# Sequence model with convolution, recurrent mixing, forgetting attention, HGRN and feed-forward blocks

A Trainium2 kernel in Tile, and a series of changes to it. Each change is traced through the code, then its result is given.

The kernel runs a chain of blocks over 512 tokens and 1024 channels: `first`, `ffn`, `fox`, `ffn`, `hgrn`, `ffn`. Weights stream from DRAM on the SP queue into three `w` slots and are split into high and low float32r parts. PE then multiplies the parts into `mm` and `ax` PSUM tiles of four slots each. Evacuations on ScalarE and VectorE fill SBUF tiles whose slots are shared by tag through `self.bufs`, and generators such as `fox_pair` and `hgrn_head` are interleaved with the projections as side work. PE and SP keep written order through `manual_schedule`; order also comes from generated semaphores for overlapping accesses and from slot releases.

## The inputs

The reference program's inputs, by name, type and shape:

~~~text
x: float32 [1, 512, 1024]
c: float32 [1, 1024]
ada_w: float32 [1, 1024, 6144]
ada_b: float32 [1, 6144]
mix_pre_g: float32 [1, 1024]
mix_post_g: float32 [1, 1024]
w_in: float32 [1, 1024, 6152]
qk_conv_w: float32 [1, 4, 2048]
qk_conv_b: float32 [1, 2048]
igate_b: float32 [1, 4]
fgate_b: float32 [1, 4]
ml_norm_g: float32 [1, 1024]
cv_dw_w: float32 [1, 31, 1024]
cv_dw_b: float32 [1, 1024]
cv_ln_g: float32 [1, 1024]
cv_ln_b: float32 [1, 1024]
w_out: float32 [1, 2048, 1024]
ffn_pre_g: float32 [1, 1024]
ffn_post_g: float32 [1, 1024]
ffn_up: float32 [1, 1024, 5632]
ffn_conv_w: float32 [1, 3, 5632]
ffn_conv_b: float32 [1, 5632]
ffn_down: float32 [1, 2816, 1024]
fox_w_in_2: float32 [1, 1024, 3088]
fox_b_f_2: float32 [1, 16]
fox_w_out_2: float32 [1, 1024, 1024]
hgrn_w_in_2: float32 [1, 1024, 4096]
hgrn_lb_table_2: float32 [3, 1024]
hgrn_gnorm_2: float32 [1, 128]
hgrn_w_out_2: float32 [1, 1024, 1024]
ffn_w_in_2: float32 [2, 1024, 5632]
ffn_w_out_2: float32 [2, 2816, 1024]
norm_gains_2: float32 [2, 4, 1024]
~~~

## The kernel

This version passes the check below. Parts that the changes do not touch are left out, as marked.

~~~python
from contextlib import contextmanager
import numpy as np
import concourse.bass as bass
import concourse.tile as tile
from concourse import mybir
from concourse.masks import make_identity
F32 = mybir.dt.float32
F32R = mybir.dt.float32r
U8 = mybir.dt.uint8
AF = mybir.ActivationFunctionType
ALU = mybir.AluOpType
PSUM = bass.MemoryType.PSUM
T = 512
HALVES = (slice(0, 256), slice(256, 512))
D = 1024
KB = 8
NH = 4
CVK = 31
FFB = 22
CHUNKS = [(0, 8), (8, 7), (15, 7)]
FOXH = 16
EPS = 1e-6
_PCOLS = [
# ... lines 24 to 28 left out
PCOL = {}
# ... lines 30 to 33 left out
NP_ = _o
def cols(v):
    v = np.asarray(v)
    v = v.reshape(-1, v.shape[-1] // 128, 128)
    return np.ascontiguousarray(v.transpose(2, 0, 1)).reshape(128, -1)
def units(w, starts):
    kb = w.shape[0] // 128
    u = np.stack([w[:, s:s + 128].reshape(kb, 128, 128).transpose(1, 0, 2) for s in starts])
    return np.ascontiguousarray(u).reshape(len(starts), 128, kb * 128)
def units_tok(w, start):
    u = []
    for g in range(4):
        blk = w[:, start + g * 256:start + (g + 1) * 256].reshape(2, 4, 128, 256)
        u.append(blk.transpose(0, 2, 1, 3).reshape(2, 128, 1024))
    return np.ascontiguousarray(np.concatenate(u))
def seq(start, n):
    return [start + 128 * i for i in range(n)]
def layout(inp):
# ... lines 52 to 54 left out
    P = np.zeros((128, NP_), np.float32)
    def put(name, a):
        o, w = PCOL[name]
        P[:a.shape[0], o:o + w] = a
# ... lines 59 to 84 left out
    def ffn(tag, up, down, first, second):
        out["up" + tag] = units(up, [s for j in range(FFB) for s in (first + 128 * j, second + 128 * j)])
        for i, (c0, n) in enumerate(CHUNKS):
            out["dn%s%d" % (tag, i)] = units(down[c0 * 128:(c0 + n) * 128], seq(0, 8))
# ... lines 89 to 102 left out
class Weights:
    def __init__(self, k, names):
        self.k = k
        self.src = [(n, u) for n, order in names for u in order]
        self.raw = []
        self.done = self.taken = 0
        self.ready = []
    def load(self, upto):
        k = self.k
        while len(self.raw) < min(upto, len(self.src)):
            n, u = self.src[len(self.raw)]
            ap = k.A[n]
            t = k.wp.tile([128, 1024], F32, name="w", tag="w", bufs=k.bufs["w"])[:, 0:ap.shape[2]]
            k.nc.sync.dma_start(t, ap[u])
            self.raw.append(t)
    def split(self, upto):
        k, nc = self.k, self.k.nc
        while self.done < min(upto, len(self.src)):
# ... lines 121 to 123 left out
            wh = k.wp.tile([128, 1024], F32R, name="wh", tag="wh", bufs=k.bufs["wh"])[:, 0:size]
            nc.scalar.copy(wh, raw)
            wl = k.wp.tile([128, 1024], F32R, name="wl", tag="wl", bufs=k.bufs["wl"])[:, 0:size]
# ... lines 127 to 149 left out
    def __init__(self, tiles):
        self.tiles = tiles
    def __getitem__(self, at):
        return self.tiles[at[1] // 4][:, at[1] % 4 * 128:at[1] % 4 * 128 + 128]
class Out:
    def __init__(self, k):
        self.k, self.y, self.last = k, [None] * KB, {}
        self.ss = k.blk("ss")
    def square(self, m, hf):
        k = self.k
        c = slice(0, T) if hf is None else HALVES[hf]
        k.square_acc(self.ss[:, c], self.y[m][:, c], m == 0)
    def r(self, hf):
        return self.k.rms(self.ss[:, HALVES[hf]], D)
class Norm:
    def __init__(self, k, g, gn, name=None):
        self.k, self.g, self.gn, self.name = k, g, gn, name
        self.U, self.rb, self.n, self.done = [], {}, [0, 0], set()
        self.ss, self.last, self.box = None, {}, {"r": {}}
# ... lines 169 to 178 left out
    def upto(self, n, hf):
        while self.n[hf] < min(n, KB):
            self.block(self.n[hf], hf)
            self.n[hf] += 1
            if self.n[hf] == KB:
                self.k.sides.append(self.pre(hf))
# ... lines 185 to 205 left out
    def get(self, kb, hf):
        k = self.k
        while hf not in self.rb:
            k.slot()
        self.upto(kb + 2, hf)
        return self.U[kb]
    def finish(self):
        while len(self.done) < 2:
            self.k.slot()
        if self.name:
            self.k.dump(self.name, self.k.X)
class ModNorm:
    box = None
    def __init__(self, k, g, gain, shift):
        self.k, self.g, self.gain, self.shift = k, g, gain, shift
        self.U, self.rb, self.n, self.ss = [], {}, [0, 0], None
# ... lines 222 to 261 left out
    def finish(self):
        self.k.dump("x1", self.k.X)
class Final:
    def __init__(self, k, g):
        self.k, self.g = k, g
# ... lines 267 to 279 left out
class Kernel:
# ... lines 281 to 288 left out
    def dump(self, name, tiles):
        if self.dump_fn:
            self.dump_fn(self, name, tiles)
    def blk(self, tag, dt=F32, shape=None):
        return self.bp.tile(shape or [128, T], dt, name=tag, tag=tag, bufs=self.bufs[tag])
    def tmp(self, dt=F32, shape=None):
        return self.blk("t", dt, shape)
    def mm(self, shape=None):
        return self.pp.tile(shape or [128, T], F32, name="mm", tag="mm", bufs=4)
    def ax(self, shape=None):
        return self.pp.tile(shape or [128, T], F32, name="ax", tag="ax", bufs=4)
    def small(self, shape, dt=F32, tag="sm", bufs=6):
        return self.sp.tile(shape, dt, name=tag, tag=tag, bufs=bufs)
    def const(self, shape, name, dt=F32):
        return self.cp.tile(shape, dt, name=name, tag=name)
    def p(self, name, i=0, n=1):
        o, _ = PCOL[name]
        return self.par[:, o + i:o + i + n]
    def post(self, fn, lag=1):
        self.posts.append([lag, fn])
# ... lines 309 to 329 left out
    def side(self, gen):
        self.waiting.append(gen)
    def flush_posts(self):
        while self.posts:
            self.posts.pop(0)[1]()
    def drain(self):
        while self.sides or self.waiting:
            self.credit = 0.0
            self.slot()
        self.flush_posts()
# ... lines 340 to 371 left out
    def group(self, n, get, evacs, kb=KB, ahead=1):
        ws = [self.W.take(ahead=n - 1 + ahead if i == 0 else 0, load=i == 0) for i in range(n)]
        pss = [self.mm() for _ in range(n)]
        for k in range(kb):
            U = get(k)
# ... lines 377 to 382 left out
    def group_halves(self, norm, evacs, extra=None, tag="Q"):
# ... lines 384 to 387 left out
        for hf, c in enumerate(HALVES):
# ... lines 389 to 393 left out
            for e, (k, i) in enumerate(sorted(((k, i) for k in range(KB) for i in range(n)), key=key)):
                U = norm.get(k, hf)
# ... lines 396 to 419 left out
    def tail_all(self, get, out, evac, nxt):
        ws = [self.W.take(ahead=3 if i == 0 else 0, load=i == 0) for i in range(4)]
        F = []
        for hf, c in enumerate(HALVES):
            pss = {}
            def run(i, k):
                (wh, wl), U = ws[i], F[k]
                self.mm3(pss[i][:, c], (wh[:, k], wl[:, k]), (U[0][:, c], U[1][:, c]), k == 0, k == KB - 1)
            def end(i, hf=hf):
                self.post(lambda ps=pss[i]: evac(i, ps, hf), 0 if i == KB - 1 else 1)
# ... lines 430 to 451 left out
            self.sides.append(nxt.chain(out, hf))
    def col_sums(self, ps, ss, more=()):
        src, n = [ss, *more], ps.shape[1]
        for i, a in enumerate(src):
# ... lines 456 to 458 left out
    def rpow(self, v):
        r = self.small([128, v.shape[1]], tag="r")
        self.nc.gpsimd.tensor_tensor(r, v, self.neghalf[:, 0:v.shape[1]], op=ALU.pow)
        return r
    def bcast(self, r):
# ... lines 464 to 467 left out
        return ps
    def rms(self, ss, n, more=()):
        tbs = ss.shape[1] // 128
        ps = self.ax([128, tbs, 128])
# ... lines 472 to 474 left out
        return self.rpow(v)
    def square_acc(self, ss, src, first):
        nc = self.nc
        if first:
# ... lines 479 to 483 left out
    def hilo(self, src, tag, tag2=None):
        nc = self.nc
        hi, lo = self.blk(tag, F32R), self.blk(tag2 or tag, F32R)
        nc.scalar.copy(hi, src)
        self.V.tensor_sub(lo, src, hi.bitcast(F32))
        return hi, lo
# ... lines 490 to 505 left out
    def load_x(self):
        X = []
# ... lines 508 to 513 left out
    def rows_hilo(self, src, tag):
# ... lines 515 to 518 left out
        return hi, lo
    def row_bcast(self, rows, h):
        hi, lo = rows
        n = hi.shape[0]
# ... lines 523 to 527 left out
    def ada_load(self, j):
        raw = [self.blk("H") for _ in range(4)]
        for i in range(4):
            self.nc.sync.dma_start(raw[i], self.A["ada0"][j][:, i * 512:(i + 1) * 512])
        return raw
    def gemv(self, get, n):
        ps = self.ax([128, n])
        for k in range(KB):
            o = k % 4 * 32
            self.PE.matmul(ps[o:o + 32], self.cs[:, k:k + 1].to_broadcast([128, 32]), get(k), start=k < 4, stop=k >= 4)
        s = self.tmp(shape=[128, n])
        self.nc.scalar.copy(s, ps)
        return s
    def to_cols(self, s):
        n = s.shape[1] // 128
        ps = self.ax([128, n, 128])
        for i in range(n):
            self.PE.matmul(ps[:, i], s[:, i * 128:(i + 1) * 128], self.sel4.to_broadcast([128, 128]), start=i == 0, stop=i == n - 1)
        return ps
    def ada_part(self, m, i, tag, tag2):
        raws = []
        for k in range(KB):
            t = self.blk(tag)
            self.nc.sync.dma_start(t, self.A["ada1"][i][:, k * 512:(k + 1) * 512])
            raws.append(t)
        acc = self.blk(tag2)
# ... lines 554 to 561 left out
        def fin():
            ps = self.ax([128, 4, 128])
            self.col_sums(ps, acc)
            self.V.tensor_add(m[:, i * 4:(i + 1) * 4], ps[:, :, 0], self.p("ada_b", 16 + i * 4, 4))
        self.fill(work(), 500000)
        return fin
    def start(self):
        nc = self.nc
        wg = self.blk("wg", shape=[128, 64])
        nc.sync.dma_start(wg, self.A["wgate"])
        X = self.load_x()
        raws = [self.ada_load(0)]
        for n in (2, 3):
            self.W.load(n)
            raws.append(self.ada_load(n - 1))
        half_c = self.const([128, 8], "half_c")
        self.V.tensor_scalar(half_c, self.p("c", 0, 8), 0.5, None, op0=ALU.mult)
        th = self.const([128, 8], "thc")
        nc.scalar.activation(th, half_c, AF.Tanh)
        self.cs = self.const([128, 8], "cs")
        self.V.scalar_tensor_tensor(self.cs, th, 1.0, half_c, op0=ALU.add, op1=ALU.mult)
        for name in ("cv_dw_w", "ml_norm_g"):
            w = self.p(name, 0, PCOL[name][1])
            self.V.tensor_scalar(w, w, 0.5, None, op0=ALU.mult)
        wgh, wgl = self.blk("wgs", F32R, [128, 8, 8]), self.blk("wgs", F32R, [128, 8, 8])
        wgv = wg.rearrange("p (k n) -> p k n", n=8)
        nc.scalar.copy(wgh, wgv)
        self.V.tensor_sub(wgl, wgv, wgh.bitcast(F32))
        rows, ms, U = {}, {}, []
        def sums(j):
            if j < KB:
                rows[j] = self.gemv(lambda k: raws[j][k // 2][:, k % 2 * 256:k % 2 * 256 + 256], 256)
        def gain(j):
            ps = self.to_cols(rows.pop(j))
            m, gp = self.small([128, 2], tag="m0"), self.small([128, 1], tag="gp")
            self.V.tensor_tensor(m, ps[:, :, 0], self.p("ada_b", 0, 16).rearrange("p (i j) -> p i j", j=8)[:, :, j],
# ... lines 598 to 600 left out
        def mod(j):
            m, gp = ms[j]
            t, hi = self.tmp(), self.blk("U", F32R)
            nc.scalar.activation(hi, X[j], AF.Identity, scale=gp, bias=m[:, 0:1])
            nc.scalar.activation(t, X[j], AF.Identity, scale=gp, bias=m[:, 0:1])
            ms[j] = t, hi
        def low(j):
            t, hi = ms.pop(j)
            lo = self.blk("U", F32R)
            self.V.tensor_sub(lo, t, hi.bitcast(F32))
            U.append((hi, lo))
        def norm(j):
            if j < KB:
                self.V.tensor_mul(X[j], X[j], rb)
        ss = [self.blk("ss"), self.blk("ss"), self.tmp()]
        for k in range(KB):
            self.square_acc(ss[(k + 1) // 4], X[k], k in (0, 3, 7))
        r = self.rms(ss[0], D, ss[1:])
        rb = self.tmp()
        sums(0)
        nc.scalar.copy(rb, self.bcast(r))
        norm(0)
        gain(0)
        ws = [self.W.take(ahead=0, load=False)]
        mod(0)
        sums(1)
        norm(1)
        low(0)
        ws.append(self.W.take(ahead=0, load=False))
        norm(2)
        gates = self.ax([8, T])
        pss = [self.mm() for _ in range(4)] + [self.ax() for _ in range(2)]
        done = [0] * 6
        for s in range(KB):
# ... lines 635 to 639 left out
            if s == 1:
                ws.append(self.W.take(ahead=0, load=False))
            elif 1 < s < 5:
                ws.append(self.W.take_blocks("G" if s == 2 else "Y"))
# ... lines 644 to 647 left out
            def run(part):
                for i, k in part:
                    wh, wl = ws[i]
                    self.mm3(pss[i], (wh[:, k], wl[:, k]), U[k], k == 0, k == KB - 1)
            def nextu(at):
                if at == (1 if s else 2):
# ... lines 654 to 661 left out
            nextu(1)
            half = len(todo) // 2
            run(todo[:half])
            nextu(2)
            sums(s + 2)
            run(todo[half:])
            nextu(3)
        return U, gates, pss
    def first(self):
# ... lines 671 to 673 left out
        G, Y = [], []
        cvw = self.p("cv_dw_w", 0, 248)
        th_ = {}
        def ev_gt(j):
            def f(ps):
                th_[j] = self.tmp()
                nc.scalar.activation(th_[j], ps, AF.Tanh, scale=0.5)
            return f
        def conv(j):
# ... lines 683 to 691 left out
            if j == 1:
                ysum.append(self.blk("ss"))
                self.V.tensor_add(ysum[0], Y[0], Y[1])
            elif j > 1:
                self.V.tensor_add(ysum[0], ysum[0], y)
        ysum = []
        mod = self.const([128, 32], "mod")
        fins = []
        def ev_a(j):
            def f(ps):
                g = self.blk("G")
                self.V.scalar_tensor_tensor(g, th_.pop(j), 1.0, ps, op0=ALU.add, op1=ALU.mult)
                G.append(g)
                self.fill(conv(j))
            return f
        for ps, ev in zip(pss, [ev_gt(0), ev_a(0), ev_gt(1), ev_a(1), ev_gt(2), ev_a(2)]):
            self.post(lambda ps=ps, ev=ev: ev(ps), 0)
        self.slot()
# ... lines 710 to 715 left out
        V = [[self.blk("X") for _ in range(2)] for _ in range(4)]
        H = [None] * 8
        qk, tho = {}, {}
        def ev_qk(h, i):
            def f(ps):
                blk = (i // 2) * 8 + h * 2 + i % 2
                w = lambda j: self.p("qk_conv_w", j * 16 + blk)
                t = self.tmp()
                nc.scalar.activation(t, ps, AF.Identity, scale=w(3), bias=self.p("qk_conv_b", blk))
                for s in range(1, 4):
                    self.V.scalar_tensor_tensor(t[:, s:], ps[:, :T - s], w(3 - s), t[:, s:], op0=ALU.mult, op1=ALU.add)
                q = self.blk("Q")
                nc.scalar.activation(q, t, AF.Silu)
                qk[h, i] = q
            return f
        def ev_o(i):
            def f(ps):
                tho[i] = self.blk("Q")
                nc.scalar.activation(tho[i], ps, AF.Tanh, scale=0.5)
            return f
        def ev_v(h):
            def f(tb, ps):
                nc.scalar.copy(V[tb][h // 2][:, (h % 2) * 256:(h % 2) * 256 + 256], ps)
            return f
        for h in range(NH):
# ... lines 741 to 749 left out
        X = self.X = self.load_x()
        def ev_h(n):
            def f(ps):
                mix.y[n] = self.blk("Q")
                nc.scalar.copy(mix.y[n], ps)
            return f
        def getH(k):
            while H[k] is None:
                self.slot()
            return H[k]
# ... lines 760 to 770 left out
        g1, sh2, sc2, g2 = [mod[:, i * 8:(i + 1) * 8] for i in range(4)]
        gm = self.const([128, 8], "gm")
        gp2 = self.const([128, 8], "gp2")
        self.gm2 = self.const([128, 8], "gm2")
        nxt = ModNorm(self, gm, gp2, sh2)
        def ev_y(n, ps, hf):
            c = slice(0, T) if hf is None else HALVES[hf]
            self.V.tensor_add(mix.y[n][:, c], mix.y[n][:, c], ps[:, c])
            mix.square(n, hf)
        def getY(k):
            while len(yhl) <= k:
                self.slot()
            return yhl[k]
# ... lines 784 to 812 left out
    def gate_chain(self, ps):
# ... lines 814 to 816 left out
        F = self.blk("Q", shape=[8, T])
        yield
        yield from self.cum_logsig(F, g8, 8)
        yield
        selI = self.ident[0:8, 0:4]
        selF = self.const([8, 4], "selF")
        self.V.tensor_scalar(selF, self.ident[0:8, 4:8], -1.0, None, op0=ALU.mult)
        yield
        psA = self.ax([4, T])
        self.PE.matmul(psA, selI, g8, start=True, stop=False)
        self.PE.matmul(psA, selF, F, start=False, stop=True)
        psF = self.ax([4, T])
        self.PE.matmul(psF, self.ident[0:8, 4:8], F, start=True, stop=True)
        yield
        Ar = self.blk("Q", shape=[4, T])
        self.V.tensor_copy(Ar, psA)
        M = self.blk("Q", shape=[4, T])
# ... lines 834 to 842 left out
        for tb in range(4):
            ts = slice(tb * 128, (tb + 1) * 128)
            self.PE.matmul(pc[:, 0, tb], Ar[:, ts], self.ident[0:4, 0:4], start=True, stop=True)
            self.PE.matmul(pc[:, 1, tb], mt[:, ts], self.ident[0:4, 0:4], start=True, stop=True)
        yield
        self.acol = self.const([128, 4, 4], "acol")
        self.V.tensor_copy(self.acol, pc[:, 0])
        self.em2 = self.const([128, 4, 4], "em2")
        nc.scalar.activation(self.em2, pc[:, 1], AF.Exp, scale=-2.0)
        self.dump("gates", [Ar, mt])
    def ml_head(self, h, qk, V, tho, H):
# ... lines 854 to 860 left out
        E = []
        for sb in range(4):
            n = T - sb * 128
            e = self.tmp()
            nc.scalar.activation(e[:, :n], nb[:, sb * 128:], AF.Exp, bias=self.acol[:, sb, h:h + 1])
            nc.gpsimd.affine_select(out=e[:, 0:128], in_=e[:, 0:128], pattern=[[1, 128]],
                                    compare_op=ALU.is_ge, fill=0.0, base=0, channel_multiplier=-1)
            E.append(e)
        def scores(sb):
# ... lines 870 to 875 left out
        def mul(sb, s):
            n = T - sb * 128
            self.V.scalar_tensor_tensor(E[sb][:, :n], s[:, :n], 1.0 / 16, E[sb][:, :n], op0=ALU.mult, op1=ALU.mult)
# ... lines 879 to 926 left out
        rbs = self.tmp()
        nc.scalar.copy(rbs, rb)
        hn = []
        for e in range(2):
# ... lines 931 to 941 left out
    def y_chain(self, Y, ys, out):
# ... lines 943 to 946 left out
        self.PE.matmul(mu, self.ones, ys, start=True, stop=True)
        vs = self.blk("ss")
        for j in range(8):
            yield
# ... lines 951 to 959 left out
        rb = self.blk("rb")
        nc.scalar.copy(rb, self.bcast(r))
        for j in range(8):
            yield
# ... lines 964 to 968 left out
    def cum_logsig(self, out, x, n):
        nc = self.nc
        a = self.tmp(shape=[n, T])
        self.V.scalar_tensor_tensor(a, x, -1.0, x, op0=ALU.mult, op1=ALU.max)
        yield
        nc.scalar.activation(a, a, AF.Exp, scale=-1.0)
        nc.scalar.activation(a, a, AF.Ln, bias=1.0)
        yield
        b = self.tmp(shape=[n, T])
        self.V.scalar_tensor_tensor(b, x, 0.0, a, op0=ALU.min, op1=ALU.subtract)
        for tb in range(4):
            ts = slice(tb * 128, (tb + 1) * 128)
            self.V.tensor_tensor_scan(out[:, ts], self.ones[0:n, :], b[:, ts],
                                      0.0 if tb == 0 else out[:, tb * 128 - 1:tb * 128],
                                      op0=ALU.mult, op1=ALU.add)
    def residual(self, x, y, rb, g):
        t = self.tmp(shape=list(x.shape))
        self.V.tensor_mul(t, y, rb)
        self.V.scalar_tensor_tensor(x, t, g, x, op0=ALU.mult, op1=ALU.add)
    def ffn(self, norm, nxt, beside=lambda j: None):
# ... lines 989 to 994 left out
            def f(ps):
                s_[j] = s = self.tmp()
                if box is None:
                    t = self.ffn_conv(ps, FFB + j)
                else:
                    t = self.tmp()
                    self.V.tensor_mul(t, ps, box["rb"])
                nc.scalar.activation(s, t, AF.Silu)
                if box is not None:
                    self.V.tensor_mul(s, s, box["rb"])
            return f
        def ev_u(j, F):
            def f(ps):
                s = s_.pop(j)
                t = self.ffn_conv(ps, j) if box is None else ps
                self.V.tensor_mul(s, s, t)
                F.append(self.hilo(s, "H"))
            return f
        def ev_d(ci, m, ps, hf=None):
            c = slice(0, T) if hf is None else HALVES[hf]
            if ci == 0:
                acc[m] = self.blk("Y")
                nc.scalar.copy(acc[m], ps)
            else:
                self.V.tensor_add(acc[m][:, c], acc[m][:, c], ps[:, c])
            if ci == len(CHUNKS) - 1:
                out.square(m, hf)
        for ci, (c0, n) in enumerate(CHUNKS):
            F = []
# ... lines 1024 to 1032 left out
            def getF(k):
                while len(F) <= k:
                    self.slot()
                return F[k]
# ... lines 1037 to 1051 left out
    def gains(self, layer, i):
        return self.p("norm_gains", (layer * 4 + i) * 8, 8)
    def proj_out(self, O, nxt):
        out = Out(self)
        def ev(m, ps, hf=None):
            c = slice(0, T) if hf is None else HALVES[hf]
            if out.y[m] is None:
                out.y[m] = self.blk("Y")
            self.nc.scalar.copy(out.y[m][:, c], ps[:, c])
            out.square(m, hf)
        def get(k):
            while O[k] is None:
                self.slot()
            return O[k]
        self.rate = 1.5
        self.group(3, get, [lambda ps, m=m: ev(m, ps) for m in range(3)])
        self.unit(O, lambda ps: ev(3, ps))
        self.drain()
        self.rate = 1.0
        self.tail(O, out, ev, nxt)
    def fox(self, norm, nxt):
        nc = self.nc
        U, box = norm.U, norm.box
        wfh, wfl = self.wf
        V = [[self.blk("G") for _ in range(2)] for _ in range(4)]
        qs, ks, O = {}, {}, [None] * 8
        fl = self.ax([FOXH, T])
        def extra(k, u, c):
            self.mm3(fl[:, c], (wfh[:, k], wfl[:, k]), u, k == 0, k == 7)
        half = lambda b: slice(b * 64, (b + 1) * 64)
        def ev_q(p):
            def f(ps):
                v = self.blk("Q")
                self.V.scalar_tensor_tensor(v, ps, -0.125, box["rb"], op0=ALU.mult, op1=ALU.mult)
                qs[p] = [self.blk("Y", F32R) for _ in range(2)], [self.blk("Z", F32R) for _ in range(2)]
                for b, (q, q2) in enumerate(zip(*qs[p])):
                    nc.gpsimd.memset(q2[half(1 - b)].bitcast(F32), 1.0)
                    nc.scalar.copy(q[half(b)], v[half(b)])
                    self.V.tensor_sub(q[half(1 - b)], v[half(b)], q[half(b)].bitcast(F32))
                    nc.scalar.copy(q2[half(b)], q[half(b)].bitcast(F32))
            return f
        def ev_k(p):
            def f(ps):
                v = self.blk("Q")
                self.V.tensor_mul(v, ps, box["rb"])
                hi, lo = [self.blk("Y", F32R) for _ in range(2)], [self.blk("Z", F32R) for _ in range(2)]
                for b, (k, k2) in enumerate(zip(hi, lo)):
                    nc.gpsimd.memset(k2[half(1 - b)].bitcast(F32), 0.0)
                    nc.scalar.copy(k[half(b)], v[half(b)])
                    nc.scalar.copy(k[half(1 - b)], v[half(b)])
                    self.V.tensor_sub(k2[half(b)], v[half(b)], k[half(b)].bitcast(F32))
                ks[p] = hi, lo
            return f
        def ev_v(g):
            def f(tb, ps):
                nc.scalar.activation(V[tb][g // 2][:, (g % 2) * 256:(g % 2) * 256 + 256], ps, AF.Copy,
                                     scale=box["r"][tb // 2][:, tb % 2:tb % 2 + 1])
            return f
        gate = self.fox_gate(fl, box)
        def first(ps):
            for _ in range(3):
                next(gate)
            ev_q(0)(ps)
        self.group_halves(norm, [first, ev_k(0), ev_q(1), ev_k(1)], extra=extra)
        self.maxside, self.rate = 2, 1.0
        self.side(gate)
        for p in range(8):
            if p % 2 == 0:
                self.unit_tok(U, ev_v(p // 2), ax=2 if p == 0 else 0)
            if p >= 2:
                self.unit(U, ev_q(p))
                self.unit(U, ev_k(p))
            self.side(self.fox_pair(p, qs, ks, V, O))
        self.proj_out(O, nxt)
    def fox_gate(self, ps, box):
        nc = self.nc
        fl = self.tmp(shape=[FOXH, T])
        self.V.tensor_mul(fl, ps, box["rb"][0:FOXH])
        self.V.tensor_scalar(fl, fl, self.p("fox_b")[0:FOXH], None, op0=ALU.add)
        C = self.tmp(shape=[FOXH, T])
        yield
        yield from self.cum_logsig(C, fl, FOXH)
        yield
        rows = self.blk("rb", F32R, [64, T])
        nc.scalar.copy(rows[0:FOXH], C)
        self.V.tensor_sub(rows[32:32 + FOXH], C, rows[0:FOXH].bitcast(F32))
        self.C = rows
    def fox_pair(self, p, qs, ks, V, O):
        nc = self.nc
        mm = self.PE.matmul
        while p not in ks or getattr(self, "C", None) is None:
            yield
        for _ in range(4 if p == 0 else 2):
            yield
        (q, q2), (k, k2) = qs[p], ks[p]
        for b in range(2):
            for o in (0, 32):
                h = 2 * p + b
                r = (1 - b) * 64 + o
                nc.scalar.dma_start(k2[b][r:r + 1].bitcast(F32), self.C[o + h:o + h + 1].bitcast(F32))
        e1 = self.blk("Q", shape=[128, 2, 256])
        e3, e2 = [self.tmp(), self.tmp()], [self.tmp(), self.tmp()]
        pr = [[e2[b][:, 384:], e1[:, b], e2[b][:, 0:384], e3[b]] for b in range(2)]
        sums = self.small([128, 2, 4], tag="sums")
        def logits(*tbs):
            L = [self.ax() for _ in range(2)]
            o, out = 0, []
            for tb in tbs:
                n = tb * 128
                out.append([L[b][:, o:o + n + 128] for b in range(2)])
                o += n + 128
            for tb, o in zip(tbs, out):
                for b in range(2):
                    mm(o[b], q[b][:, tb * 128:tb * 128 + 128], k[b][:, :tb * 128 + 128], start=tb == tbs[0], stop=False)
            for tb, o in zip(tbs, out):
                for b in range(2):
                    mm(o[b], q2[b][:, tb * 128:tb * 128 + 128], k2[b][:, :tb * 128 + 128], start=False, stop=tb == tbs[-1])
            return out
        def soft(tb, L):
            for b in range(2):
                e = pr[b][tb]
                diag = L[b][:, tb * 128:]
                self.V.tensor_add(diag, diag, self.maskb)
                mn = self.small([128, 1], tag="mn")
                self.V.tensor_reduce(out=mn, in_=L[b], axis=mybir.AxisListType.X, op=ALU.min)
                nc.scalar.activation(e, L[b], AF.Exp, scale=-1.0, bias=mn, accum_out=sums[:, b, tb:tb + 1])
        L3 = logits(3)
        yield
        soft(3, L3[0])
        L2 = logits(2)
        yield
        soft(2, L2[0])
        L1 = logits(1, 0)
        yield
        soft(1, L1[0])
        soft(0, L1[1])
        rs = self.small([128, 2, 4], tag="rs")
        self.V.reciprocal(rs, sums)
        for tb in (3, 2, 0, 1):
            for b in range(2):
                self.V.tensor_scalar(pr[b][tb], pr[b][tb], rs[:, b, tb:tb + 1], None, op0=ALU.mult)
        yield
        yield
        def trans(bank, b, *tbs):
            o = 0
            for tb in tbs:
                for sb in range(tb + 1):
                    self.PE.transpose(bank[:, o:o + 128], pr[b][tb][:, sb * 128:(sb + 1) * 128], self.ident)
                    o += 128
            return bank
        T3 = [trans(self.ax(), b, 3) for b in range(2)]
        yield
        nc.scalar.copy(e3[0], T3[0])
        self.V.tensor_copy(e3[1], T3[1])
        T2 = [trans(self.ax(), b, 2, 0) for b in range(2)]
        yield
        nc.scalar.copy(e2[0], T2[0])
        self.V.tensor_copy(e2[1], T2[1])
        T1 = self.ax([128, 2, 256])
        for b in range(2):
            trans(T1[:, b], b, 1)
        yield
        nc.scalar.copy(e1, T1)
        yield
        po = self.ax()
# ... lines 1217 to 1224 left out
        if self.dump_fn:
            t = self.tmp()
            nc.scalar.copy(t, po)
            self.dump("foxo%d" % p, [t])
        O[p] = self.hilo(po, "H")
    def lower_bound(self):
        nc = self.nc
        t = self.p("lb", 0, 24)
        row = lambda a, i: a[:, i * 8:(i + 1) * 8]
        mx = self.const([128, 8], "lbm")
        self.V.tensor_max(mx, row(t, 0), row(t, 1))
        self.V.tensor_max(mx, mx, row(t, 2))
        e = self.const([128, 24], "lbe")
        for i in range(3):
            self.V.tensor_sub(row(e, i), row(t, i), mx)
        nc.scalar.activation(e, e, AF.Exp)
        a = self.const([128, 8], "lba")
        self.V.tensor_add(a, row(e, 0), row(e, 1))
        s = self.const([128, 8], "lbs")
        self.V.tensor_add(s, a, row(e, 2))
        self.V.reciprocal(s, s)
        self.lb = self.const([128, 8], "lbv")
        self.V.tensor_mul(self.lb, a, s)
        self.oml = self.const([128, 8], "oml")
        self.V.tensor_scalar(self.oml, self.lb, -1.0, 1.0, op0=ALU.mult, op1=ALU.add)
    def level_masks(self):
        nc = self.nc
        m = self.const([128, 7, 64], "lmask", U8)
        for i, B in enumerate((64, 32, 16, 8, 4, 2, 1)):
            f = self.tmp(shape=[128, 64])
            nc.gpsimd.memset(f, 1.0)
            nn = 64 // B
            if nn > 1:
                v, pat = f.rearrange("p (n b) -> p n b", b=B), lambda s: [[s, nn], [0, B]]
            else:
                v, pat = f, lambda s: [[0, B]]
            nc.gpsimd.affine_select(out=v, in_=v, pattern=pat(-2 * B), compare_op=ALU.is_ge, fill=0.0,
                                    base=0, channel_multiplier=1)
            nc.gpsimd.affine_select(out=v, in_=v, pattern=pat(2 * B), compare_op=ALU.is_ge, fill=0.0,
                                    base=B - 1, channel_multiplier=-1)
            self.V.tensor_copy(m[:, i], f)
        self.lmask = m
    def fox_setup(self):
        nc = self.nc
        n = 8 * FOXH
        wf = self.blk("G", shape=[128, n])
        nc.sync.dma_start(wf, self.A["wff"])
        wfh, wfl = self.const([128, 8, FOXH], "wfh", F32R), self.const([128, 8, FOXH], "wfl", F32R)
        wfv = wf.rearrange("p (k n) -> p k n", n=FOXH)
        nc.scalar.copy(wfh, wfv)
        self.V.tensor_sub(wfl, wfv, wfh.bitcast(F32))
        self.wf = wfh, wfl
        self.maskb = self.const([128, 128], "maskb")
        nc.gpsimd.memset(self.maskb, 0.0)
        nc.gpsimd.affine_select(out=self.maskb, in_=self.maskb, pattern=[[-1, 128]], compare_op=ALU.is_ge,
                                fill=1.0e30, base=0, channel_multiplier=1)
    def hgrn(self, norm, nxt):
        nc = self.nc
        U, box = norm.U, norm.box
        Fs, qs, gs, O = {}, {}, {}, [None] * 8
        V = [[None] * 2 for _ in range(4)]
        def ev_f(h):
            def f(ps):
                t = self.tmp()
                self.V.tensor_mul(t, ps, box["rb"])
                nc.scalar.activation(t, t, AF.Sigmoid)
                f = self.blk("G")
                self.V.tensor_scalar(f, t, self.oml[:, h:h + 1], self.lb[:, h:h + 1], op0=ALU.mult, op1=ALU.add)
                Fs[h] = f
            return f
        def ev_q(h):
            def f(ps):
                q = self.blk("Q")
                self.V.tensor_mul(q, ps, box["rb"])
                qs[h] = q
            return f
        def ev_g(h):
            def f(ps):
                g = self.blk("Q")
                self.V.tensor_mul(g, ps, box["rb"])
                nc.scalar.activation(g, g, AF.Silu)
                gs[h] = g
            return f
        def ev_v(g):
            def f(tb, ps):
                if V[tb][g // 2] is None:
                    V[tb][g // 2] = self.blk("Y")
                nc.scalar.activation(V[tb][g // 2][:, (g % 2) * 256:(g % 2) * 256 + 256], ps, AF.Copy,
                                     scale=box["r"][tb // 2][:, tb % 2:tb % 2 + 1])
            return f
        self.group_halves(norm, [ev_f(h) for h in range(6)])
        for h in range(6, 8):
            self.unit(U, ev_f(h))
        self.maxside, self.rate = 3, 1.1
        for h in range(6):
            self.side(self.hgrn_head(h, Fs, qs, gs, V, O))
            self.unit(U, ev_q(h))
            self.unit(U, ev_g(h))
            if h % 2 == 0:
                self.unit_tok(U, ev_v(h // 2))
        for h in (6, 7):
            self.side(self.hgrn_head(h, Fs, qs, gs, V, O))
            self.unit(U, ev_q(h))
        self.unit_tok(U, ev_v(3))
        for h in (6, 7):
            self.unit(U, ev_g(h))
        self.proj_out(O, nxt)
    def hgrn_head(self, h, Fs, qs, gs, V, O):
# ... lines 1333 to 1339 left out
        for tb in range(4):
            ts = slice(tb * 128, (tb + 1) * 128)
            self.V.tensor_tensor_scan(bl[:, ts], self.ones, bl[:, ts], 0.0, op0=ALU.mult, op1=ALU.add)
        while h not in qs:
            yield
        q = qs[h]
        mm = self.PE.matmul
        pd = self.ax()
        for i in range(4):
            ts = slice(i * 128, (i + 1) * 128)
            mm(pd[:, ts], kk[:, ts], q[:, ts], start=True, stop=True)
        Pd = self.tmp()
        i4 = lambda a: a.rearrange("p (i n) -> p i n", n=128)
        def factors(B):
            v = lambda a: a.rearrange("p (n two b) -> p n two b", two=2, b=B)
            nn = T // (2 * B)
            bm = v(bl)[:, :, 0, B - 1:B].to_broadcast([128, nn, B])
            W = self.tmp()
            self.V.tensor_sub(v(W)[:, :, 0], bm, v(bl)[:, :, 0])
# ... lines 1359 to 1361 left out
        def mult(B, W):
            v = lambda a: a.rearrange("p (n two b) -> p n two b", two=2, b=B)
            self.V.tensor_mul(v(W)[:, :, 0], v(W)[:, :, 0], v(kk)[:, :, 0])
            self.V.tensor_mul(v(W)[:, :, 1], v(W)[:, :, 1], v(q)[:, :, 1])
        def prod(W):
            ps = self.ax()
            for i in range(4):
                ts = slice(i * 128, (i + 1) * 128)
                mm(ps[:, ts], W[:, ts], W[:, ts], start=True, stop=True)
            return ps
        def put(li, B, ps):
            half = lambda a: a.rearrange("p (i n two b) -> p i n two b", i=4, two=2, b=B)[:, :, :, 1]
            self.V.copy_predicated(half(Pd), self.lmask[:, li].rearrange("p (n b) -> p n b", b=B)[:, None]
                                           .to_broadcast([128, 4, 64 // B, B]), half(ps))
        Bs = (64, 32, 16, 8, 4, 2, 1)
        W = factors(Bs[0])
        yield
        self.V.tensor_tensor(i4(Pd), i4(pd), self.ident[:, None, :].to_broadcast([128, 4, 128]), op=ALU.mult)
        ps = None
        for li, B in enumerate(Bs):
# ... lines 1382 to 1387 left out
            W = Wn
# ... lines 1389 to 1391 left out
        EL, ER = self.tmp(), self.tmp()
# ... lines 1393 to 1408 left out
        po2 = self.ax([128, 2, 256])
        for i, l in enumerate((3, 1)):
            for j, r in enumerate((1, 3)):
                mm(po2[:, i, j * 128:(j + 1) * 128], tile_(EL, l), tile_(ER, r), start=True, stop=True)
        yield
        P1 = EL[:, 0:256].rearrange("p (i n) -> p i n", i=2)
        nc.scalar.copy(P1, po1)
        P2 = ER.rearrange("p (i n) -> p i n", i=2)
        nc.scalar.copy(P2, po2)
        yield
        while V[3][h // 4] is None or h not in gs:
            yield
        po = self.ax()
        vs = lambda s: V[s][h // 4][:, (h % 4) * 128:(h % 4 + 1) * 128]
        for i in range(4):
            mm(tile_(po, i), vs(i), tile_(Pd, i), start=i == 0, stop=False)
        mm(tile_(po, 1), vs(0), P1[:, 0], start=False, stop=False)
        mm(tile_(po, 3), vs(2), P1[:, 1], start=False, stop=False)
        mm(po[:, 256:], vs(0), P2[:, 0], start=False, stop=False)
        mm(po[:, 256:], vs(1), P2[:, 1], start=False, stop=True)
        yield
        sq = self.tmp()
        nc.scalar.activation(sq, po, AF.Square)
        yield
        r = self.rms(sq, 128)
        yield
        rbo = self.bcast(r)
        yield
        rbs = self.tmp()
        nc.scalar.copy(rbs, rbo)
        o = self.tmp()
        self.V.scalar_tensor_tensor(o, po, self.p("gnorm"), rbs, op0=ALU.mult, op1=ALU.mult)
        self.V.tensor_mul(o, o, gs[h])
        self.dump("hgo%d" % h, [o])
        O[h] = self.hilo(o, "H")
    def run(self):
        tc, nc = self.tc, self.nc
        self.bufs = {"w": 3, "wh": 4, "wl": 4, "X": 8, "U": 16, "Y": 8, "G": 8, "Q": 8, "Z": 8, "H": 16, "t": 8, "rb": 2, "ss": 3, "wg": 1, "wgs": 2}
        every = lambda n: [(n, range(self.A[n].shape[0]))]
        some = lambda n, a, b: [(n, range(a, b))]
        names = every("wglu")
        for h in range(NH):
            names += some("wqk", 4 * h, 4 * h + 4) + some("wv", 2 * h, 2 * h + 2) + some("wo", 2 * h, 2 * h + 2)
        names += every("woh") + every("woy")
        def ffn(tag):
            out = []
            for i, (c0, n) in enumerate(CHUNKS):
                out += some("up" + tag, 2 * c0, 2 * (c0 + n)) + every("dn%s%d" % (tag, i))
            return out
        names += ffn("a") + some("wfqk", 0, 4)
        for p in range(8):
            if p % 2 == 0:
                names += some("wfv", p, p + 2)
            if p >= 2:
                names += some("wfqk", 2 * p, 2 * p + 2)
        names += every("wfo") + ffn("b") + every("whf")
        for h in range(6):
            names += some("whqg", 2 * h, 2 * h + 2)
            if h % 2 == 0:
                names += some("whv", h, h + 2)
        names += some("whqg", 12, 13) + some("whqg", 14, 15) + some("whv", 6, 8) + some("whqg", 13, 14) + some("whqg", 15, 16)
        names += every("who") + ffn("c")
        with tc.tile_pool(name="cp", bufs=1) as self.cp, tc.tile_pool(name="sp", bufs=8) as self.sp, \
                tc.tile_pool(name="bp", bufs=1) as self.bp, tc.tile_pool(name="wp", bufs=1) as self.wp, \
                tc.tile_pool(name="pp", bufs=1, space=PSUM) as self.pp, tc.manual_schedule(engines={mybir.EngineType.PE, mybir.EngineType.SP}):
            self.W = Weights(self, names)
            self.setup()
            norm, beside = self.first()
            nxt = Norm(self, self.gm2, self.gains(0, 0), "x2")
            self.ffn(norm, nxt, beside)
            if self.stop == 1:
                return
            norm, nxt = nxt, Norm(self, self.gains(0, 1), self.gains(0, 2), "xmid0")
            self.fox(norm, nxt)
            if self.stop == 2:
                return
            norm, nxt = nxt, Norm(self, self.gains(0, 3), self.gains(1, 0), "xend0")
            self.ffn(norm, nxt)
            if self.stop == 3:
                return
            norm, nxt = nxt, Norm(self, self.gains(1, 1), self.gains(1, 2), "xmid1")
            self.hgrn(norm, nxt)
            if self.stop == 4:
                return
            norm, nxt = nxt, Final(self, self.gains(1, 3))
            self.ffn(norm, nxt)
            self.drain()
def kernel(**inputs):
    import concourse.bacc as bacc
    from concourse.bass_utils import run_bass_kernel_spmd
    arrays = layout(inputs)
    nc = bacc.Bacc("TRN2", target_bir_lowering=False, num_devices=1, dynamic_dma_scratch_size=256)
    A = {n: nc.dram_tensor("in_" + n, a.shape, F32, kind="ExternalInput").ap() for n, a in arrays.items()}
    out = nc.dram_tensor("out_0_dram", (128, KB * T), F32, kind="ExternalOutput").ap()
# ... lines 1503 to 1508 left out
~~~

## The check

Each version is built for the chip and then run in the instruction-level simulator with its race detector on. The run must end, and the outputs must be finite and agree with the reference within bounds. A version can fail by a data race (a PSUM bank conflict among them), a semaphore race, a deadlock, NaN or inf, wrong values, a read of memory that it has not written, or a refusal by the build. The simulator fills memory that was never written with NaN and refuses most reads of bytes that still belong to an earlier tile. Tile gives a tile its slot at its first write; tiles of one tag take their slots in the order in which the code first writes them, while other ready work may be reordered; a deadlock over slots is found when the kernel is built.

## Change 1, to the kernel above

~~~diff
--- before.py
+++ after.py
@@ -1443,7 +1443,7 @@
         O[h] = self.hilo(o, "H")
     def run(self):
         tc, nc = self.tc, self.nc
-        self.bufs = {"w": 3, "wh": 4, "wl": 4, "X": 8, "U": 16, "Y": 8, "G": 8, "Q": 8, "Z": 8, "H": 16, "t": 8, "rb": 2, "ss": 3, "wg": 1, "wgs": 2}
+        self.bufs = {"w": 3, "wh": 4, "wl": 4, "X": 8, "U": 16, "Y": 8, "G": 8, "Q": 7, "Z": 8, "H": 16, "t": 8, "rb": 2, "ss": 3, "wg": 1, "wgs": 2}
         every = lambda n: [(n, range(self.A[n].shape[0]))]
         some = lambda n, a, b: [(n, range(a, b))]
         names = every("wglu")
~~~

The change lowers the number of slots of tag `Q` from eight to seven for the whole kernel. Two things are to be checked: whether the `Q` tiles that `ev_h` stores in `mix.y` are never more than seven live at once, and whether the `qs` and `gs` tiles in `hgrn` are released by `hgrn_head` before later `Q` tiles must be written.

`ev_h(n)` runs `mix.y[n] = self.blk("Q")`, and `Out` gives `y` `KB`, that is eight, entries. Each tile is used again: `ev_y(n, ps, hf)` adds the second product into `mix.y[n][:, c]`, and `tail_all` calls its `evac(i, ps, hf)` inside `for hf, c in enumerate(HALVES)`. Columns 256 to 511 of `mix.y[0]` therefore get their second product only in the second pass, after the first pass over all eight outputs. None of the eight can leave before the eighth is written, and there are seven slots.

The circle closes on PE, which `manual_schedule` keeps in written order. The eighth `nc.scalar.copy(mix.y[n], ps)` waits for a `Q` slot, so its `ps` keeps one of four `mm` slots. Three remain for the four accumulators of `ws` in `tail_all`. The fourth one's first matmul waits, PE stops, no second pass comes, and the seven `Q` slots stay held.

The `qs` and `gs` tiles do not decide: `run` calls `hgrn` after `first`, and their matmuls stand behind the blocked one.

Verdict: it deadlocks.

Result: the version deadlocked.

~~~text
DeadlockException: Deadlock detected!
Tile Z_8218 (needed by I-8220, InstMemset from kernel.py::1088) is waiting for a slot of tag 'Z' (without tag= or offset=, a tile's tag is its name) of pool 'bp' (bufs=8); all of that tag's slots are held by Z_7668, Z_7669, Z_7682, Z_7683, Z_7696, Z_7697, Z_7710, Z_7711.
Tile Q_3597 (needed by I-3598, InstTensorCopy from kernel.py::754) is waiting for a slot of tag 'Q' (without tag= or offset=, a tile's tag is its name) of pool 'bp' (bufs=7); all of that tag's slots are held by Q_3281, Q_3283, Q_3285, Q_3287, Q_3405, Q_3459, Q_3513.
Tile mm_3584 (needed by I-3594, InstMatmult from kernel.py::343) is waiting for a slot of tag 'mm' (without tag= or offset=, a tile's tag is its name) of pool 'pp' (bufs=4); all of that tag's slots are held by mm_3503, mm_3581, mm_3582, mm_3583.
[cut]
~~~

## Change 2, to the kernel above

~~~diff
--- before.py
+++ after.py
@@ -1170,8 +1170,6 @@
         def soft(tb, L):
             for b in range(2):
                 e = pr[b][tb]
-                diag = L[b][:, tb * 128:]
-                self.V.tensor_add(diag, diag, self.maskb)
                 mn = self.small([128, 1], tag="mn")
                 self.V.tensor_reduce(out=mn, in_=L[b], axis=mybir.AxisListType.X, op=ALU.min)
                 nc.scalar.activation(e, L[b], AF.Exp, scale=-1.0, bias=mn, accum_out=sums[:, b, tb:tb + 1])
~~~

The change removes from `soft` the addition of `maskb` to the diagonal block of each logits tile. Two things are to be checked: whether keys later than the query still get zero weight in `pr` and `sums`, and whether `mn`, taken over the whole of `L[b]`, is still the minimum over the permitted keys alone.

`fox_setup` leaves 0.0 in `maskb` where partition minus column is at least 0 and puts 1.0e30 elsewhere; the partition is the query, the column the key. `logits` takes `k[b][:, :tb * 128 + 128]`, so later blocks are never formed, but inside the diagonal block each query meets all 128 keys. `ev_q` scales by `-0.125`, so `L[b]` is negated, and the activation gives exp(`mn` - `L`). With 1.0e30 added a later key weighed 0. Without it, query row i of a block keeps 127 - i later keys at positive weight, in `pr` and through `accum_out` in `sums`. The added `C` row is a running sum of log-sigmoids and never rises, so it lowers `L` further for later keys and favours them.

`mn` is now the minimum over later keys as well. That shift alone divides out, since `rs` is the reciprocal of `sums` under the same `mn`.

The weights themselves are wrong in every row but the last of each block. No slot changes, and `tensor_reduce` still waits for the matmuls; `O[p]` takes in future tokens and the output differs from the reference.

Verdict: it gives wrong values.

Result: the version gave wrong values.

~~~text
output 0 (1, 512, 1024): relative error 1.081e+00 (under 2e-2 is asked for); farthest at (0, 488, 775): 5.734550476074219 for -6.447196006774902
~~~

## Change 3, to the kernel above

~~~diff
--- before.py
+++ after.py
@@ -1128,7 +1128,9 @@
         fl = self.tmp(shape=[FOXH, T])
         self.V.tensor_mul(fl, ps, box["rb"][0:FOXH])
         self.V.tensor_scalar(fl, fl, self.p("fox_b")[0:FOXH], None, op0=ALU.add)
-        C = self.tmp(shape=[FOXH, T])
+        Z = self.tmp(shape=[64, T])
+        self.V.memset(Z, 0.0)
+        C = Z[0:FOXH]
         yield
         yield from self.cum_logsig(C, fl, FOXH)
         yield
~~~

The change replaces the tile `C` in `fox_gate` by the first sixteen rows of a zeroed 64-row tile `Z`, first written before `cum_logsig` starts. Two things are to be checked: whether the `t` slots suffice with `Z` taking its slot ahead of `a` and `b`, and whether the scans in `cum_logsig` write the view `C` correctly after the `memset`.

Tag `t` has eight slots. The gate used to write first `fl`, `a`, `b`, then `C`; now the order is `fl`, `Z`, `a`, `b`. `fl` and `a` are last read by the line that fills `b`, so the gate holds at most four. `ev_q`, `ev_k` and `ev_v` take no `t` tile. `fox_pair`, which takes four in `e3` and `e2`, loops until `self.C` is set, after the last lines that read `Z`. Those readers, `nc.scalar.copy(rows[0:FOXH], C)` and the `tensor_sub` after it, need nothing from any pair, so `Z` gives its slot back and the slots suffice.

`Z[0:FOXH]` starts at row 0, so `out[:, ts]` names the same 16 rows and 128 columns as before. The `memset` and the scans overlap in one tile, so every scan is ordered after the `memset`. The first scan starts from 0.0 and each later one from column `tb * 128 - 1`, which the preceding scan wrote, again an overlap. The four scans overwrite all 512 columns. Rows 16 to 63 stay zero and nothing reads them.

Verdict: it passes the check.

Result: the version passed the check.
